# A change to a kernel

A Trainium2 kernel in Tile. Each change is traced through the code before it is run; then its result is given, and at the end why.

## The inputs

From the reference program:

~~~python
D_MODEL = 1024
BATCH = 1
SEQ = 256
DEPTH = 2
D_FF = 2816
RET_HEADS = 4
RET_QK_DIM = 128
RET_V_DIM = 128
RET_CHUNK = 128
MLA_HEADS = 8
MLA_NOPE = 64
MLA_ROPE = 32
MLA_V = 64
Q_LORA = 256
KV_LORA = 128
Q_BLOCK = 128
ROPE_THETA = 10000.0
EPS = 1e-6
RET_Q_W = RET_HEADS * RET_QK_DIM
RET_V_W = RET_HEADS * RET_V_DIM
IN_SPLITS = [RET_Q_W, RET_Q_W, RET_V_W, RET_V_W, Q_LORA, KV_LORA, MLA_ROPE]
IN_WIDTH = sum(IN_SPLITS)
IN_OFFSETS = list(np.cumsum(IN_SPLITS)[:-1])
MIX_WIDTH = RET_HEADS * RET_V_DIM + MLA_HEADS * MLA_V
kernel_name = "hybrid_retention_mla_macaron"
_drawn_inputs = setup_inputs
def setup_inputs(seed: int = 0) -> dict:
    key = jax.random.key(seed)
    ks = iter(jax.random.split(key, 32))
    L, D, F = DEPTH, D_MODEL, D_FF
    def w(shape, fan_in):
        return jax.random.normal(next(ks), shape, jnp.float32) * (fan_in ** -0.5)
    def gain(shape):
        return 1.0 + 0.02 * jax.random.normal(next(ks), shape, jnp.float32)
    x = jax.random.normal(next(ks), (BATCH, SEQ, D), jnp.float32)
    positions = jnp.broadcast_to(jnp.arange(SEQ, dtype=jnp.int32)[None], (BATCH, SEQ))
    return {
        "x": x,
        "positions": positions,
        "ffn1_norm": gain((L, D)),
        "ffn1_w_gate": w((L, D, F), D),
        "ffn1_w_up": w((L, D, F), D),
        "ffn1_w_down": w((L, F, D), F),
        "mix_norm": gain((L, D)),
        "w_in": w((L, D, IN_WIDTH), D),
        "ret_head_norm": gain((L, RET_HEADS, RET_V_DIM)),
        "q_lat_norm": gain((L, Q_LORA)),
        "w_uq": w((L, Q_LORA, MLA_HEADS * (MLA_NOPE + MLA_ROPE)), Q_LORA),
        "kv_lat_norm": gain((L, KV_LORA)),
        "w_ukv": w((L, KV_LORA, MLA_HEADS * (MLA_NOPE + MLA_V)), KV_LORA),
        "qn_nope": gain((L, MLA_NOPE)),
        "qn_rope": gain((L, MLA_ROPE)),
        "kn_nope": gain((L, MLA_NOPE)),
        "kn_rope": gain((L, MLA_ROPE)),
        "w_o": w((L, MIX_WIDTH, D), MIX_WIDTH),
        "ffn2_norm": gain((L, D)),
        "ffn2_w_gate": w((L, D, F), D),
        "ffn2_w_up": w((L, D, F), D),
        "ffn2_w_down": w((L, F, D), F),
    }
def setup_inputs(seed=0):
    import zlib
    import numpy as np
    out = dict(_drawn_inputs(seed))
    spreads = {}
    factors = {'ffn1_norm': 3.624,
     'ret_head_norm': 5.019,
     'q_lat_norm': 8.0,
     'kv_lat_norm': 8.0,
     'qn_nope': 8.0,
     'qn_rope': 8.0,
     'kn_nope': 8.0,
     'kn_rope': 8.0,
     'ffn2_norm': 5.107}
    for name, (base, spread) in spreads.items():
        noise = np.random.default_rng([zlib.crc32(name.encode()), seed]).standard_normal(out[name].shape)
        drawn = base * np.exp(spread * noise) if base else spread * noise
        out[name] = __import__('jax').numpy.asarray(drawn.astype(out[name].dtype))
    for name, factor in factors.items():
        out[name] = (out[name] * factor).astype(out[name].dtype)
    return out
~~~

## The kernel

This version passes the check below.

~~~python
import math
from contextlib import ExitStack
import numpy as np
import concourse.bacc as _bacc
import concourse.bass as bass
import concourse.tile as tile
from concourse import mybir
from concourse._compat import with_exitstack
from concourse.bass_utils import run_bass_kernel_spmd
from concourse.masks import make_identity
F32 = mybir.dt.float32
F32R = mybir.dt.float32r
I32 = mybir.dt.int32
AF = mybir.ActivationFunctionType
ALU = mybir.AluOpType
AX = mybir.AxisListType
P = 128
L = 2
D = 1024
KD = 8
S = 256
NT = 2
F = 2816
NF = 22
RH = 4
MH = 8
NOPE = 64
ROPE = 32
QK = NOPE + ROPE
EPS = 1e-6
SCALE = float(np.float32(QK) ** np.float32(-0.5))
NIF = 80
UW = 1024
RQ_SPLIT = [(0, 1, 2, 3), (4,), (5, 6, 7)]
RG_SPLIT = [(0, 1, 2, 3, 4), (5, 6, 7)]
C_MASK = 0
C_DEC = C_MASK + 384
C_INV = C_DEC + RH * 384
C_N3 = C_INV + NIF
C_N24 = C_N3 + 6
CW = C_N24 + 24
G_F1, G_MIX, G_F2, G_QL, G_KL, G_RH, G_QN, G_KN = 0, 8, 16, 24, 26, 27, 31, 32
GC = 33
GR = GC + 2 * ROPE
FFN_WIDTHS = [UW] * (2 * NF + NF)
WIDTHS = (FFN_WIDTHS + [2 * 416] * 4 + [UW] * 4 + [768] * 2 + [UW] + [UW] * 12 + [UW] * 8 + FFN_WIDTHS) * L
W_LAYER = sum(WIDTHS) // L
DN_ORDER = ([(d, k) for d in range(2) for k in range(NF - 2)] + [(d, k) for d in range(2) for k in (NF - 2, NF - 1)]
            + [(d, k) for d in range(2, KD) for k in range(NF)])
WO_ORDER = [(0, 0), (1, 0), (2, 0), (0, 1), (1, 1), (2, 1), (3, 0), (3, 1)]
def _short(v, bits):
    m, e = math.frexp(v)
    return math.ldexp(round(math.ldexp(m, bits)), e - bits)
@with_exitstack
def body(ctx: ExitStack, tc, xT_d, pos_d, cst_d, gn_d, w_d, out_d):
    nc = tc.nc
    const = ctx.enter_context(tc.tile_pool(name="const", bufs=1))
    wp = ctx.enter_context(tc.tile_pool(name="wp", bufs=3))
    xp = ctx.enter_context(tc.tile_pool(name="xp", bufs=1))
    hp = ctx.enter_context(tc.tile_pool(name="hp", bufs=1))
    tp = ctx.enter_context(tc.tile_pool(name="tp", bufs=2))
    ap = ctx.enter_context(tc.tile_pool(name="ap", bufs=1))
    sp = ctx.enter_context(tc.tile_pool(name="sp", bufs=2))
    mm2 = ctx.enter_context(tc.tile_pool(name="mm2", bufs=2, space=bass.MemoryType.PSUM))
    aux = ctx.enter_context(tc.tile_pool(name="aux", bufs=2, space=bass.MemoryType.PSUM))
    def ps2(name):
        return mm2.tile([P, 2, 512], F32, tag="mm2", name=name)
    def psS(name):
        return aux.tile([P, 512], F32, tag="sS", name=name)
    def ps1(name):
        return aux.tile([P, 512], F32, tag="aux", name=name)
    mm = nc.tensor.matmul
    tt = nc.vector.tensor_tensor
    stt = nc.vector.scalar_tensor_tensor
    ts = nc.vector.tensor_scalar
    act = nc.scalar.activation
    def split(h, lo, x, gain=None):
        if gain is None:
            act(out=h, in_=x, func=AF.Copy)
            tt(out=lo, in0=x, in1=h.bitcast(F32), op=ALU.subtract)
        else:
            act(out=h, in_=x, func=AF.Copy, scale=gain)
            stt(out=lo, in0=x, scalar=gain, in1=h.bitcast(F32), op0=ALU.mult, op1=ALU.subtract)
    units = []
    emitted = []
    off = [0]
    def add_unit(ncols, pieces=1, gains=None):
        units.append((off[0], ncols, pieces, gains))
        off[0] += ncols
        return len(units) - 1
    def emit_unit():
        o, n, pieces, gains = units[len(emitted)]
        i = len(emitted)
        assert n == WIDTHS[i]
        src = w_d[o * P:(o + n) * P].rearrange("(p c) -> p c", p=P)
        raw = wp.tile([P, UW], F32, tag="raw", name=f"raw{i}", bufs=4)
        hi = wp.tile([P, UW], F32R, tag="whi", name=f"whi{i}", bufs=7)
        lo = wp.tile([P, UW], F32R, tag="wlo", name=f"wlo{i}", bufs=7)
        step = n // pieces
        dstep = step if i < 4 else n
        for c in range(0, n, dstep):
            nc.sync.dma_start(out=raw[:, c:c + dstep], in_=src[:, c:c + dstep])
            if i == 0 and c == 0:
                nc.sync.dma_start(out=gn, in_=gn_d)
            if i < 2:
                xs = slice(UW * i + c, UW * i + c + dstep)
                nc.sync.dma_start(out=xt[:, xs], in_=xT_d[:, xs])
        segs = gains or [(c, step, None) for c in range(0, n, step)]
        for c, w, g in segs:
            split(hi[:, c:c + w], lo[:, c:c + w], raw[:, c:c + w], g)
        emitted.append((hi, lo))
    def get(i, ahead=2):
        while len(emitted) <= min(i + ahead, len(units) - 1):
            emit_unit()
        return emitted[i]
    xt = xp.tile([P, KD * S], F32, tag="x", name="x")
    x = [xt[:, d * S:(d + 1) * S] for d in range(KD)]
    gn = const.tile([P, L, GR], F32, name="gn")
    cst = const.tile([P, CW], F32, name="cst")
    posi = const.tile([P, NT], I32, name="posi")
    ident = const.tile([P, P], F32, name="ident")
    ones = const.tile([P, P], F32, name="ones")
    mhalf = const.tile([P, 8], F32, name="mhalf")
    plan = []
    for l in range(L):
        e = {}
        def ffn_units(first):
            gu = [add_unit(UW, 2 if first and f < 4 else 1) for f in range(2 * NF)]
            dn = [add_unit(UW) for _ in range(22)]
            return gu, dn
        e["f1"] = ffn_units(l == 0)
        e["ckq"] = [add_unit(2 * 416) for _ in range(4)]
        e["rq"] = [add_unit(UW) for _ in range(4)]
        gcol = lambda c: gn[:, l, c:c + 1]
        e["uq"] = [add_unit(768, 1, [(0, 768, gcol(G_QL + j))]) for j in range(2)]
        e["ukv"] = add_unit(1024, 1, [(0, 1024, gcol(G_KL))])
        for r in ("rg", "rk", "rv"):
            e[r] = [add_unit(UW) for _ in range(4)]
        hg = [(256 * j, 256, gcol(G_RH + j)) for j in range(RH)]
        e["wo"] = [add_unit(UW, 1, hg if half else None) for _, half in WO_ORDER]
        e["f2"] = ffn_units(False)
        plan.append(e)
    class Norm:
        pass
    def prep(d, st, gcol):
        xhl = hp.tile([P, 2, S], F32R, tag=f"xhl{d}", name=f"xhl{d}")
        split(xhl[:, 0], xhl[:, 1], x[d], gcol)
        st.xhl.append(xhl)
    def prep_sq(d, st, pool=False):
        sq = tp.tile([P, S], F32, tag="sq", name="sq", bufs=3)
        if pool:
            nc.gpsimd.tensor_tensor(out=sq, in0=x[d], in1=x[d], op=ALU.mult)
        else:
            act(out=sq, in_=x[d], func=AF.Square)
        if d == 0:
            st.acc = sq
        else:
            acc = tp.tile([P, S], F32, tag="acc", name="acc")
            (nc.gpsimd.tensor_tensor if pool else tt)(out=acc, in0=st.acc, in1=sq, op=ALU.add)
            st.acc = acc
    def new_norm():
        st = Norm()
        st.xhl = []
        return st
    def rsqrt(dst, src, k):
        if k <= 8:
            nc.gpsimd.tensor_tensor(out=dst, in0=src, in1=mhalf[:, :k], op=ALU.pow)
            return
        ts(out=dst.bitcast(I32), in0=src.bitcast(I32), scalar1=-0.5, scalar2=float(0x5F3759DF), op0=ALU.mult, op1=ALU.add)
        a = sp.tile([P, 48], F32, tag="nwa", name="nwa", bufs=1)[:, :k]
        b = sp.tile([P, 48], F32, tag="nwb", name="nwb", bufs=1)[:, :k]
        for _ in range(3):
            tt(out=a, in0=dst, in1=dst, op=ALU.mult)
            stt(out=b, in0=a, scalar=-0.5, in1=src, op0=ALU.mult, op1=ALU.mult)
            last = stt(out=dst, in0=b, scalar=1.5, in1=dst, op0=ALU.add, op1=ALU.mult)
        return last
    def rstd_of(st):
        ps = ps1("ss")
        for t in range(NT):
            tok = slice(t * P, (t + 1) * P)
            mm(out=ps[:, t:t + 1], lhsT=st.acc[:, tok], rhs=ones[:, 0:1], start=True, stop=True)
        ms = sp.tile([P, NT], F32, tag="ms", name="ms")
        ts(out=ms, in0=ps[:, :NT], scalar1=1.0 / D, scalar2=EPS, op0=ALU.mult, op1=ALU.add)
        st.ms = ms
    def rstd_rows(st):
        st.rstd = sp.tile([P, NT], F32, tag="rstd", name="rstd")
        rsqrt(st.rstd, st.ms, NT)
        st.dg = sp.tile([P, NT, P], F32, tag="dg", name="dg", bufs=1)
        for t in range(NT):
            ts(out=st.dg[:, t], in0=ident, scalar1=st.rstd[:, t:t + 1], scalar2=None, op0=ALU.mult)
    def rstd_bc(st):
        pb = ps1("rb")
        mm(out=pb[:, :S], lhsT=ones, rhs=st.dg.rearrange("p t c -> p (t c)"), start=True, stop=True)
        st.rbc = sp.tile([P, S], F32, tag="rbc", name="rbc", bufs=1)
        act(out=st.rbc, in_=pb[:, :S], func=AF.Copy)
    def block(ps, hi, lo, xhl, k, last):
        if k == 0:
            mm(out=ps, lhsT=hi, rhs=xhl.rearrange("p a s -> p (a s)"), start=True, stop=False)
            mm(out=ps[:, :S], lhsT=lo, rhs=xhl[:, 0], start=False, stop=False)
        else:
            mm(out=ps[:, :S], lhsT=lo, rhs=xhl[:, 0], start=False, stop=False)
            return mm(out=ps, lhsT=hi, rhs=xhl.rearrange("p a s -> p (a s)"), start=False, stop=last)
    def residual(d, ps, alpha):
        x1 = tp.tile([P, S], F32, tag="x1", name="x1")
        if alpha == 1.0:
            tt(out=x1, in0=ps[:, :S], in1=x[d], op=ALU.add)
            tt(out=x[d], in0=ps[:, S:], in1=x1, op=ALU.add)
        else:
            stt(out=x1, in0=ps[:, :S], scalar=alpha, in1=x[d], op0=ALU.mult, op1=ALU.add)
            stt(out=x[d], in0=ps[:, S:], scalar=alpha, in1=x1, op0=ALU.mult, op1=ALU.add)
    def ffn(st, gu, dn, nxt, gnext, first=False):
        h = []
        pgu = {}
        def gu_mm(f, ks=range(KD)):
            if f not in pgu:
                pgu[f] = ps2(f"gu{f}")
            ps = pgu[f]
            for k in ks:
                hi, lo = get(gu[2 * f + k // 4])
                for j in range(2):
                    c = slice((k % 4 * 2 + j) * P, (k % 4 * 2 + j + 1) * P)
                    m = block(ps[:, j], hi[:, c], lo[:, c], st.xhl[k], k, k == KD - 1)
            return m
        held = {}
        def gu_sum(f):
            ps = pgu.pop(f)
            a = tp.tile([P, 2, S], F32, tag="ga", name="ga")
            act(out=a, in_=ps[:, :, :S], func=AF.Copy)
            t = tp.tile([P, 2, S], F32, tag="gt", name="gt")
            tt(out=t, in0=ps[:, :, S:], in1=a, op=ALU.add)
            held[f] = t
        def gu_evict(f):
            if f not in held:
                gu_sum(f)
            t = held.pop(f)
            tt(out=t, in0=t, in1=st.rbc.unsqueeze(1).broadcast_to([P, 2, S]), op=ALU.mult)
            s = tp.tile([P, S], F32, tag="gs", name="gs")
            act(out=s, in_=t[:, 0], func=AF.Silu)
            hf = tp.tile([P, S], F32, tag="gh", name="gh")
            tt(out=hf, in0=s, in1=t[:, 1], op=ALU.mult)
            if f % 2 == 0:
                h.append(hp.tile([P, 2, 2, S], F32R, tag=f"h{f // 2}", name=f"h{f}"))
            hh = h[f // 2]
            split(hh[:, f % 2, 0], hh[:, f % 2, 1], hf)
        gu_mm(0)
        if first:
            m = gu_mm(1, range(6))
            with tc.issue_after(m.ins):
                rstd_of(st)
            rstd_rows(st)
            gu_mm(1, range(6, KD))
            gu_sum(0)
            m = gu_mm(2, range(3))
            with tc.issue_after(m.ins):
                rstd_bc(st)
            gu_evict(0)
            gu_evict(1)
            gu_mm(2, range(3, KD))
            gu_evict(2)
        else:
            rstd_of(st)
            rstd_rows(st)
            gu_mm(1, range(2))
            rstd_bc(st)
            gu_evict(0)
            gu_mm(1, range(2, KD))
            gu_evict(1)
        for f in range(3 if first else 2, NF):
            gu_mm(f)
            gu_evict(f)
        pss = {}
        for b, (d, k) in enumerate(DN_ORDER):
            if k == 0:
                pss[d] = (psS if d % 2 else ps1)(f"dn{d}")
            hi, lo = get(dn[b // 8])
            c = slice((b % 8) * P, (b % 8 + 1) * P)
            hk = h[k // 2][:, k % 2]
            if nxt is None and d == KD - 1:
                o = pss[d][:, :S]
                mm(out=o, lhsT=hi[:, c], rhs=hk[:, 0], start=(k == 0), stop=False)
                mm(out=o, lhsT=lo[:, c], rhs=hk[:, 0], start=False, stop=False)
                mm(out=o, lhsT=hi[:, c], rhs=hk[:, 1], start=False, stop=(k == NF - 1))
                if k == NF - 1:
                    stt(out=x[d], in0=o, scalar=0.5, in1=x[d], op0=ALU.mult, op1=ALU.add)
                    nc.sync.dma_start(out=out_d[d], in_=x[d])
                continue
            block(pss[d], hi[:, c], lo[:, c], hk, k, k == NF - 1)
            if k < NF - 1:
                continue
            residual(d, pss[d], 0.5)
            if nxt is not None:
                prep(d, nxt, gnext(d))
                prep_sq(d, nxt)
            else:
                nc.sync.dma_start(out=out_d[d], in_=x[d])
    def rope_tables():
        pf = const.tile([P, NT], F32, name="pf")
        nc.vector.tensor_copy(out=pf, in_=posi)
        two_pi = 2.0 * math.pi
        T1 = two_pi * 128.0
        a1 = _short(T1, 12)
        a2 = round((T1 - a1) * 2.0 ** 14) / 2.0 ** 14
        a3 = T1 - a1 - a2
        b1 = _short(two_pi, 12)
        b2 = two_pi - b1
        magic = 1.5 * 2.0 ** 23
        lim = 3.1415925
        cs = const.tile([P, 2, NT, NIF], F32, name="cs")
        ang = ap.tile([P, NT, NIF], F32, tag="rt0", name="ang")
        k1 = ap.tile([P, NT, NIF], F32, tag="rt1", name="k1")
        k2 = ap.tile([P, NT, NIF], F32, tag="rt2", name="k2")
        rr = ap.tile([P, 2, NT, NIF], F32, tag="rt3", name="rr")
        for t in range(NT):
            ts(out=ang[:, t], in0=cst[:, C_INV:C_INV + NIF], scalar1=pf[:, t:t + 1], scalar2=None, op0=ALU.mult)
        def rnd(k, src, period):
            ts(out=k, in0=src, scalar1=1.0 / period, scalar2=magic, op0=ALU.mult, op1=ALU.add)
            ts(out=k, in0=k, scalar1=magic, scalar2=None, op0=ALU.subtract)
        def sub(dst, k, c, src):
            stt(out=dst, in0=k, scalar=-c, in1=src, op0=ALU.mult, op1=ALU.add)
        rnd(k1, ang, T1)
        sub(ang, k1, a1, ang)
        sub(ang, k1, a2, ang)
        sub(k2, k1, a3, ang)
        rnd(k2, k2, two_pi)
        sub(ang, k2, b1, ang)
        sub(ang, k2, b2, ang)
        r = rr[:, 1]
        sub(r, k1, a3, ang)
        for edge, op, way in ((math.pi, ALU.is_gt, 1.0), (-math.pi, ALU.is_lt, -1.0)):
            ts(out=k1, in0=r, scalar1=edge, scalar2=None, op0=op)
            sub(r, k1, way * b1, r)
            sub(r, k1, way * b2, r)
        ts(out=r, in0=r, scalar1=lim, scalar2=-lim, op0=ALU.min, op1=ALU.max)
        stt(out=rr[:, 0], in0=r, scalar=-1.0, in1=r, op0=ALU.mult, op1=ALU.max)
        ts(out=rr[:, 0], in0=rr[:, 0], scalar1=-1.0, scalar2=math.pi / 2, op0=ALU.mult, op1=ALU.add)
        act(out=cs, in_=rr, func=AF.Sin)
        return cs
    def mix(l, st, e, cs, nxt, gnext):
        gcol = lambda c: gn[:, l, c:c + 1]
        def proj(us, width, ps, ks=range(KD), ahead=5):
            for k in ks:
                hi, lo = get(us[k // 2], ahead)
                c = slice((k % 2) * width, (k % 2 + 1) * width)
                for t in range(NT):
                    tok = slice(t * P, (t + 1) * P)
                    xh, xl = st.xhl[k][:, 0, tok], st.xhl[k][:, 1, tok]
                    o = ps[:, t, :width]
                    mm(out=o, lhsT=xh, rhs=hi[:, c], start=(k == 0), stop=False)
                    mm(out=o, lhsT=xh, rhs=lo[:, c], start=False, stop=False)
                    mm(out=o, lhsT=xl, rhs=hi[:, c], start=False, stop=(k == KD - 1))
            return ps
        pc = proj(e["ckq"], 416, ps2("ckq"))
        rstd_of(st)
        sv = sp.tile([P, 4, NT], F32, tag="sv", name="sv")
        ss = sp.tile([P, 3, NT], F32, tag="ss3", name="ss3")
        segs = ((0, 256), (256, 384), (384, 416))
        for t in range(NT):
            junk = tp.tile([P, 2 * S], F32, tag="ga", name="junk")
            for j, (a, b) in enumerate(segs):
                act(out=junk[:, a:b], in_=pc[:, t, a:b], func=AF.Square, accum_out=ss[:, j, t:t + 1])
        ts(out=sv[:, 0], in0=st.ms, scalar1=EPS, scalar2=None, op0=ALU.mult)
        tt(out=ss, in0=ss, in1=cst[:, C_N3:C_N3 + 6].rearrange("p (j t) -> p j t", t=NT), op=ALU.mult)
        tt(out=sv[:, 1:], in0=ss, in1=sv[:, 0:1].broadcast_to([P, 3, NT]), op=ALU.add)
        nc.vector.tensor_copy(out=sv[:, 0], in_=st.ms)
        rs = sp.tile([P, 4, NT], F32, tag="rs", name="rs")
        rsqrt(rs.rearrange("p j t -> p (j t)"), sv.rearrange("p j t -> p (j t)"), 8)
        rstd = rs[:, 0]
        ct = ap.tile([P, 3, NT, 64], F32, tag="ct", name="ct", bufs=1)
        for t in range(NT):
            r = rstd[:, t:t + 1]
            ts(out=ct[:, 0, t], in0=cs[:, 0, t, :64], scalar1=r, scalar2=None, op0=ALU.mult)
            ts(out=ct[:, 1, t], in0=cs[:, 1, t, :64], scalar1=r, scalar2=-1.0, op0=ALU.mult, op1=ALU.mult)
            ts(out=ct[:, 2, t], in0=cs[:, 1, t, :64], scalar1=r, scalar2=None, op0=ALU.mult)
        mq = ap.tile([P, NT, 4, 16], F32, tag="mq", name="mq", bufs=1)
        mk = ap.tile([P, NT, 4, 16], F32, tag="mk", name="mk", bufs=1)
        for m, go in ((mq, GC), (mk, GC + ROPE)):
            g1 = gn[:, l, go:go + 16].unsqueeze(1).broadcast_to([P, NT, 16])
            g2 = gn[:, l, go + 16:go + 32].unsqueeze(1).broadcast_to([P, NT, 16])
            cm, sm = cs[:, 0, :, 64:], cs[:, 1, :, 64:]
            gp = nc.gpsimd.tensor_tensor
            gp(out=m[:, :, 0], in0=cm, in1=g1, op=ALU.mult)
            gp(out=m[:, :, 1], in0=cm, in1=g2, op=ALU.mult)
            gp(out=m[:, :, 2], in0=sm, in1=g2, op=ALU.mult)
            gp(out=m[:, :, 3], in0=sm, in1=g1, op=ALU.mult)
        gqk = sp.tile([P, 1], F32, tag="gqk", name="gqk")
        nc.gpsimd.tensor_tensor(out=gqk, in0=gcol(G_QN), in1=gcol(G_KN), op=ALU.mult)
        def rot(dst, src, cosb, sinb, tmp, heads, n):
            sh = [P, heads, n]
            tt(out=tmp[:, :, 0], in0=src[:, :, 1], in1=sinb[0].broadcast_to(sh), op=ALU.mult)
            tt(out=tmp[:, :, 1], in0=src[:, :, 0], in1=sinb[1].broadcast_to(sh), op=ALU.mult)
            tt(out=dst[:, :, 0], in0=src[:, :, 0], in1=cosb[0].broadcast_to(sh), op=ALU.mult)
            tt(out=dst[:, :, 1], in0=src[:, :, 1], in1=cosb[1].broadcast_to(sh), op=ALU.mult)
            tt(out=dst[:, :, 0], in0=dst[:, :, 0], in1=tmp[:, :, 0], op=ALU.subtract)
            tt(out=dst[:, :, 1], in0=dst[:, :, 1], in1=tmp[:, :, 1], op=ALU.add)
        prq = ps2("rq")
        chl = []
        krt = []
        cns = []
        for t in range(NT):
            cn = tp.tile([P, 2 * S], F32, tag="gt", name="cn")
            for j, (a, b) in enumerate(segs):
                act(out=cn[:, a:b], in_=pc[:, t, a:b], func=AF.Copy, scale=rs[:, 1 + j, t:t + 1])
            cns.append(cn)
        for t in range(NT):
            proj(e["rq"], 512, prq, RQ_SPLIT[t], 3)
            cn = cns[t]
            pt = ps1("ctr")
            for j in range(3):
                nc.tensor.transpose(out=pt[:, j * P:(j + 1) * P], in_=cn[:, j * P:(j + 1) * P], identity=ident)
            ch = ap.tile([P, 2, 3, P], F32R, tag=f"chl{t}", name=f"chl{t}")
            split(ch[:, 0].rearrange("p j s -> p (j s)"), ch[:, 1].rearrange("p j s -> p (j s)"), pt[:, :384])
            chl.append(ch)
            kr = ap.tile([P, 1, 2, 16], F32, tag=f"kr{t}", name=f"kr{t}")
            kx = ap.tile([P, 1, 2, 16], F32, tag="kx", name="kx", bufs=2)
            m = mk[:, t]
            rot(kr, cn[:, 384:416].rearrange("p (o a b) -> p o a b", o=1, a=2),
                (m[:, 0:1], m[:, 1:2]), (m[:, 2:3], m[:, 3:4]), kx, 1, 16)
            krt.append(kr)
        def evict(ps, dst):
            for t in range(NT):
                act(out=dst[:, t], in_=ps[:, t], func=AF.Copy)
        def ret_rope(raw, tag, name):
            hv = raw.rearrange("p t (h a b) -> p t h a b", h=RH, a=2)
            x2 = hp.tile([P, NT, RH, 2, 64], F32, tag="h1", name="rx")
            for j in range(2):
                tt(out=x2[:, :, :, j], in0=hv[:, :, :, 1 - j],
                   in1=ct[:, 1 + j].unsqueeze(2).broadcast_to([P, NT, RH, 64]), op=ALU.mult)
            hf = raw.rearrange("p t (g b) -> p t g b", b=64)
            tt(out=hf, in0=hf, in1=ct[:, 0].unsqueeze(2).broadcast_to([P, NT, 2 * RH, 64]), op=ALU.mult)
            rf = raw.rearrange("p t c -> p (t c)")
            tt(out=rf, in0=rf, in1=x2.rearrange("p t h a b -> p (t h a b)"), op=ALU.add)
            out = hp.tile([P, RH, S], F32, tag=tag, name=name)
            for t in range(NT):
                pt = ps1("rtr")
                for h in range(RH):
                    nc.tensor.transpose(out=pt[:, h * P:(h + 1) * P], in_=raw[:, t, h * P:(h + 1) * P], identity=ident)
                act(out=out[:, :, t * P:(t + 1) * P], in_=pt.rearrange("p (h s) -> p h s", h=RH), func=AF.Copy)
            return out
        rqr = hp.tile([P, NT, 512], F32, tag="h8", name="rqr")
        proj(e["rq"], 512, prq, RQ_SPLIT[2], 3)
        evict(prq, rqr)
        qT = [hp.tile([P, 4, S], F32, tag=f"h{2 + i}", name=f"qT{i}") for i in range(2)]
        kT = [hp.tile([P, 4, S], F32, tag=f"h{4 + i}", name=f"kT{i}") for i in range(2)]
        vvt = hp.tile([P, NT, 512], F32, tag="h9", name="vv")
        vv = [vvt[:, t] for t in range(NT)]
        red = nc.vector.tensor_reduce
        qfs, kfs = [], []
        for t in range(NT):
            ch = chl[t]
            pq = ps2(f"q{t}")
            for half in range(2):
                o = pq[:, half, :384]
                for j in range(2):
                    hi, lo = get(e["uq"][j], 4)
                    c = slice(half * 384, half * 384 + 384)
                    mm(out=o, lhsT=ch[:, 0, j], rhs=hi[:, c], start=(j == 0), stop=False)
                    mm(out=o, lhsT=ch[:, 0, j], rhs=lo[:, c], start=False, stop=False)
                    mm(out=o, lhsT=ch[:, 1, j], rhs=hi[:, c], start=False, stop=(j == 1))
            hi, lo = get(e["ukv"], 4)
            pk = [ps1(f"k{t}"), ps1(f"v{t}")]
            for half in range(2):
                c = slice(half * 512, half * 512 + 512)
                mm(out=pk[half], lhsT=ch[:, 0, 2], rhs=hi[:, c], start=True, stop=False)
                mm(out=pk[half], lhsT=ch[:, 0, 2], rhs=lo[:, c], start=False, stop=False)
                mm(out=pk[half], lhsT=ch[:, 1, 2], rhs=hi[:, c], start=False, stop=True)
            qf = (hp if t else ap).tile([P, MH, QK], F32, tag="h7" if t else "qf", name="qf")
            act(out=qf.rearrange("p (a h) c -> p a (h c)", a=2), in_=pq[:, :, :384], func=AF.Copy)
            kf = (hp if t else ap).tile([P, MH, QK], F32, tag="h10" if t else "kf", name="kf")
            nc.vector.tensor_copy(out=kf[:, :, :NOPE], in_=pk[0].rearrange("p (h c) -> p h c", h=MH))
            act(out=vv[t], in_=pk[1], func=AF.Copy)
            act(out=kf[:, :, NOPE:], in_=krt[t].rearrange("p o a b -> p o (a b)").broadcast_to([P, MH, ROPE]), func=AF.Copy)
            qfs.append(qf)
            kfs.append(kf)
        prg = ps2("rg")
        get(e["rg"][3], 0)
        s24 = sp.tile([P, NT, 24], F32, tag="s24", name="s24")
        for t in range(NT):
            qf, kf = qfs[t], kfs[t]
            sqq = hp.tile([P, MH, QK], F32, tag="h1" if t else "h6", name="sqq")
            act(out=sqq, in_=qf, func=AF.Square)
            sqk = tp.tile([P, MH, NOPE], F32, tag="ga", name="sqk")
            act(out=sqk, in_=kf[:, :, :NOPE], func=AF.Square)
            red(out=s24[:, t, 0:8], in_=sqq[:, :, :NOPE], axis=AX.X, op=ALU.add)
            red(out=s24[:, t, 8:16], in_=sqq[:, :, NOPE:], axis=AX.X, op=ALU.add)
            red(out=s24[:, t, 16:24], in_=sqk, axis=AX.X, op=ALU.add)
        tt(out=s24, in0=s24, in1=cst[:, C_N24:C_N24 + 24].unsqueeze(1).broadcast_to([P, NT, 24]), op=ALU.mult)
        ts(out=s24, in0=s24, scalar1=EPS, scalar2=None, op0=ALU.add)
        r48 = sp.tile([P, NT, 24], F32, tag="r24", name="r24")
        newton = rsqrt(r48.rearrange("p t c -> p (t c)"), s24.rearrange("p t c -> p (t c)"), 48)
        for t in range(NT):
            qf, kf, r24 = qfs[t], kfs[t], r48[:, t]
            rb = lambda a, m: r24[:, a:a + MH].unsqueeze(2).broadcast_to([P, MH, m])
            tt(out=qf[:, :, :NOPE], in0=qf[:, :, :NOPE], in1=rb(0, NOPE), op=ALU.mult)
            qr = ap.tile([P, MH, 2, 16], F32, tag="qr", name="qr", bufs=1)
            tt(out=qr.rearrange("p h a b -> p h (a b)"), in0=qf[:, :, NOPE:], in1=rb(8, ROPE), op=ALU.mult)
            tt(out=kf[:, :, :NOPE], in0=kf[:, :, :NOPE], in1=rb(16, NOPE), op=ALU.mult)
            qx = ap.tile([P, MH, 2, 16], F32, tag="qx", name="qx", bufs=1)
            m = mq[:, t]
            rot(qf[:, :, NOPE:].rearrange("p h (a b) -> p h a b", a=2), qr,
                (m[:, 0:1], m[:, 1:2]), (m[:, 2:3], m[:, 3:4]), qx, MH, 16)
            proj(e["rg"], 512, prg, RG_SPLIT[t], 3 - RG_SPLIT[t][-1] // 2)
            for q4 in range(2):
                for src, dst, g in ((qf, qT, gqk[:QK]), (kf, kT, None)):
                    pt = ps1("qtr")
                    for h in range(4):
                        nc.tensor.transpose(out=pt[:QK, h * P:(h + 1) * P], in_=src[:, 4 * q4 + h], identity=ident)
                    o = dst[q4][:QK, :, t * P:(t + 1) * P]
                    i = pt[:QK].rearrange("p (h s) -> p h s", h=4)
                    if g is None:
                        act(out=o, in_=i, func=AF.Copy)
                    else:
                        act(out=o, in_=i, func=AF.Copy, scale=g)
        sg = [tp.tile([P, 512], F32, tag="gt", name="sg") for _ in range(NT)]
        for t in range(NT):
            act(out=sg[t], in_=prg[:, t], func=AF.Silu, scale=rstd[:, t:t + 1])
        with tc.issue_after(newton.ins):
            get(e["rk"][0], 2)
            rqT = ret_rope(rqr, "h0", "rqT")
        yhl = [None] * KD
        def head(h, po):
            ps = psS(f"s{h}")
            q, k = qT[h // 4][:QK, h % 4], kT[h // 4][:QK, h % 4]
            mm(out=ps[:, :P], lhsT=q[:, :P], rhs=k[:, :P], start=True, stop=True)
            mm(out=ps[:, P:384], lhsT=q[:, P:], rhs=k, start=True, stop=True)
            sm = ap.tile([P, 384], F32, tag="sm", name="sm", bufs=3)
            mx = sp.tile([P, 2], F32, tag="mx", name="mx", bufs=4)
            sums = sp.tile([P, 2], F32, tag="sums", name="sums", bufs=4)
            for t, (a, b) in enumerate(((0, P), (P, 384))):
                nc.vector.tensor_tensor_reduce(
                    out=sm[:, a:b], in0=ps[:, a:b], in1=cst[:, C_MASK + a:C_MASK + b], scale=-SCALE, scalar=3.0e38,
                    op0=ALU.add, op1=ALU.min, accum_out=mx[:, t:t + 1])
                act(out=sm[:, a:b], in_=sm[:, a:b], func=AF.Exp, bias=mx[:, t:t + 1],
                    scale=-1.0, accum_out=sums[:, t:t + 1])
            rc = sp.tile([P, 2], F32, tag="rc", name="rc", bufs=4)
            nc.vector.reciprocal(out=rc, in_=sums)
            for t, (a, b) in enumerate(((0, P), (P, 384))):
                act(out=sm[:, a:b], in_=sm[:, a:b], func=AF.Copy, scale=rc[:, t:t + 1])
            pp = ps1(f"pT{h}")
            for b in range(3):
                nc.tensor.transpose(out=pp[:, b * P:(b + 1) * P], in_=sm[:, b * P:(b + 1) * P], identity=ident)
            pT = ap.tile([P, 384], F32, tag="pT", name="pT", bufs=2)
            act(out=pT, in_=pp[:, :384], func=AF.Copy)
            r = slice(64 * (h % 2), 64 * (h % 2) + 64)
            c = slice(64 * h, 64 * h + 64)
            mm(out=po[r, :P], lhsT=vv[0][:, c], rhs=pT[:, :P], start=True, stop=True)
            mm(out=po[r, P:S], lhsT=vv[0][:, c], rhs=pT[:, P:S], start=True, stop=False)
            mm(out=po[r, P:S], lhsT=vv[1][:, c], rhs=pT[:, S:384], start=False, stop=True)
        rkr = hp.tile([P, NT, 512], F32, tag="h8", name="rkr")
        prk = ps2("rk")
        for h in range(MH):
            if h % 4 == 0:
                ym = hp.tile([P, 2, 2, S], F32R, tag=f"h{6 + h // 4}", name=f"ym{h // 4}")
            if h % 2 == 0:
                po = ps1(f"o{h // 2}")
            head(h, po)
            if h % 2 == 1:
                j = h % 4 // 2
                split(ym[:, j, 0], ym[:, j, 1], po[:, :S])
                yhl[RH + h // 2] = ym[:, j]
            if h < 4:
                proj(e["rk"], 512, prk, (2 * h, 2 * h + 1))
            if h == 3:
                evict(prk, rkr)
                prv = ps2("rv")
            if h == 4:
                rkT = ret_rope(rkr, "h1", "rkT")
                sd = []
                for r in range(RH):
                    ps = ps1(f"rs{r}")
                    mm(out=ps[:, :S], lhsT=rkT[:, r, :P], rhs=rqT[:, r], start=True, stop=True)
                    mm(out=ps[:, S:384], lhsT=rkT[:, r, P:], rhs=rqT[:, r, P:], start=True, stop=True)
                    sr = ap.tile([P, 384], F32, tag=f"sd{r}", name=f"sd{r}")
                    tt(out=sr, in0=ps[:, :384], in1=cst[:, C_DEC + 384 * r:C_DEC + 384 * (r + 1)], op=ALU.mult)
                    sd.append(sr)
            if h >= 4:
                proj(e["rv"], 512, prv, (2 * h - 8, 2 * h - 7))
        rv = hp.tile([P, NT, 512], F32, tag="h10", name="rv")
        for t in range(NT):
            ts(out=rv[:, t], in0=prv[:, t], scalar1=rstd[:, t:t + 1], scalar2=None, op0=ALU.mult)
        pss = {}
        def wo_unit(u):
            pr, half = WO_ORDER[u]
            if half == 0:
                if pr < 2:
                    pp = ps2(f"wo{pr}")
                    pss[pr] = [pp[:, 0], pp[:, 1]]
                else:
                    pss[pr] = [(psS if pr == 2 else ps1)(f"wo{pr}{i}") for i in range(2)]
            hi, lo = get(e["wo"][u])
            for ki in range(4):
                for i in range(2):
                    c = slice((2 * ki + i) * P, (2 * ki + i + 1) * P)
                    k = ki if half else 4 + ki
                    block(pss[pr][i], hi[:, c], lo[:, c], yhl[k], 4 * half + ki, half == 1 and ki == 3)
            if half:
                for i in range(2):
                    d = 2 * pr + i
                    residual(d, pss[pr][i], 1.0)
                    prep(d, nxt, gnext(d))
                    prep_sq(d, nxt)
        yr = [hp.tile([P, 2, 2, S], F32R, tag=f"h{i}", name=f"yr{i}") for i in range(2)]
        yn = hp.tile([P, NT, RH, P], F32, tag="h8", name="yn")
        pys = []
        for t in range(NT):
            py = ps1(f"ry{t}")
            for h in range(RH):
                c = slice(h * P, (h + 1) * P)
                if t == 0:
                    mm(out=py[:, c], lhsT=sd[h][:, :P], rhs=rv[:, 0, c], start=True, stop=True)
                else:
                    mm(out=py[:, c], lhsT=sd[h][:, P:S], rhs=rv[:, 0, c], start=True, stop=False)
                    mm(out=py[:, c], lhsT=sd[h][:, S:], rhs=rv[:, 1, c], start=False, stop=True)
            pys.append(py)
        for t in range(NT):
            py = pys[t]
            sq = tp.tile([P, RH, P], F32, tag="ga", name="ysq")
            act(out=sq.rearrange("p h e -> p (h e)"), in_=py, func=AF.Square)
            ss = sp.tile([P, RH], F32, tag="yss", name="yss")
            red(out=ss, in_=sq, axis=AX.X, op=ALU.add)
            ts(out=ss, in0=ss, scalar1=1.0 / P, scalar2=EPS, op0=ALU.mult, op1=ALU.add)
            ry = sp.tile([P, RH], F32, tag="yr", name="yr")
            rsqrt(ry, ss, RH)
            tt(out=yn[:, t].rearrange("p h e -> p (h e)"), in0=py, in1=sg[t], op=ALU.mult)
            tt(out=yn[:, t], in0=yn[:, t], in1=ry.unsqueeze(2).broadcast_to([P, RH, P]), op=ALU.mult)
        for u in range(2):
            wo_unit(u)
        for t in range(NT):
            pt = ps1("ytr")
            for h in range(RH):
                nc.tensor.transpose(out=pt[:, h * P:(h + 1) * P], in_=yn[:, t, h], identity=ident)
            tok = slice(t * P, (t + 1) * P)
            for i in range(2):
                split(yr[i][:, :, 0, tok], yr[i][:, :, 1, tok],
                      pt[:, i * S:(i + 1) * S].rearrange("p (h s) -> p h s", h=2))
        for h in range(RH):
            yhl[h] = yr[h // 2][:, h % 2]
        for u in range(2, 8):
            wo_unit(u)
    st = new_norm()
    nc.vector.memset(ones, 1.0)
    nc.gpsimd.memset(mhalf, -0.5)
    warm = const.tile([P, 1], F32, name="warm")
    act(out=warm, in_=ones[:, 0:1], func=AF.Silu)
    pw = ps1("warm")
    for _ in range(10):
        mm(out=pw[:, :P], lhsT=ones, rhs=ones, start=True, stop=True)
    get(0, 1)
    for d in range(KD):
        prep(d, st, gn[:, 0, G_F1 + d:G_F1 + d + 1])
    get(3, 0)
    for d in range(KD):
        prep_sq(d, st, True)
    make_identity(nc, ident)
    cs = None
    for l in range(L):
        e = plan[l]
        col = lambda base, ll=l: (lambda d: gn[:, ll, base + d:base + d + 1])
        n1 = new_norm()
        ffn(st, *e["f1"], n1, col(G_MIX), l == 0)
        if l == 0:
            nc.sync.dma_start(out=cst, in_=cst_d)
            nc.sync.dma_start(out=posi, in_=pos_d)
            cs = rope_tables()
        n2 = new_norm()
        mix(l, n1, e, cs, n2, col(G_F2))
        if l + 1 < L:
            st = new_norm()
            ffn(n2, *e["f2"], st, col(G_F1, l + 1))
        else:
            ffn(n2, *e["f2"], None, None)
def _consts():
    c = np.zeros((P, CW), np.float32)
    tri = np.where(np.arange(P)[:, None] >= np.arange(P)[None, :], 0.0, -1e30).astype(np.float32)
    c[:, C_MASK:C_MASK + P] = tri
    c[:, C_MASK + 2 * P:C_MASK + 3 * P] = tri
    lg = np.log(1.0 - 2.0 ** (-5.0 - np.arange(RH, dtype=np.float64)))
    m = np.arange(P)[:, None]
    cc = np.arange(S)[None, :]
    rel = cc - m
    for h in range(RH):
        dec = np.where(rel >= 0, np.exp(np.maximum(rel, 0) * lg[h]), 0.0) * P ** -0.5
        c[:, C_DEC + 384 * h:C_DEC + 384 * h + S] = dec
        c[:, C_DEC + 384 * h + S:C_DEC + 384 * (h + 1)] = dec[:, :P]
    o = C_INV
    for dim in (P, ROPE):
        e = np.arange(0, dim, 2, dtype=np.float32) / np.float32(dim)
        inv = np.float32(1.0) / (10000.0 ** e.astype(np.float64)).astype(np.float32)
        c[:, o:o + dim // 2] = inv
        o += dim // 2
    c[:, C_N3:C_N3 + 6] = np.repeat(np.array([1 / 256, 1 / 128, 1 / 32], np.float32), NT)
    c[:, C_N24:C_N24 + 24] = np.repeat(np.array([1 / 64, 1 / 32, 1 / 64], np.float32), 8)
    return c
def _pack_w(l, a):
    out = np.empty((P, W_LAYER), np.float32)
    o = 0
    def put(blk):
        nonlocal o
        n = blk.size // P
        out[:, o:o + n] = blk.reshape(P, n)
        o += n
    def ffn(p):
        g = a[p + "_w_gate"][l].reshape(KD, P, NF, P)
        u = a[p + "_w_up"][l].reshape(KD, P, NF, P)
        gu = np.stack([g, u], axis=3)
        put(gu.transpose(1, 2, 0, 3, 4))
        wd = a[p + "_w_down"][l].reshape(NF, P, KD, P)
        put(np.stack([wd[k, :, d] for d, k in DN_ORDER], axis=1))
    ffn("ffn1")
    w = a["w_in"][l].reshape(KD, P, -1)
    put(w[:, :, 2048:].transpose(1, 0, 2))
    put(w[:, :, :512].transpose(1, 0, 2))
    put(a["w_uq"][l].reshape(2, P, 768).transpose(1, 0, 2))
    kv = a["w_ukv"][l].reshape(P, MH, 2, 64)
    put(kv.transpose(0, 2, 1, 3))
    for j in (3, 1, 2):
        put(w[:, :, 512 * j:512 * (j + 1)].transpose(1, 0, 2))
    wo = a["w_o"][l].reshape(2, 4, P, 4, 2, P)
    for pr, half in WO_ORDER:
        put(wo[1 - half, :, :, pr].transpose(1, 0, 2, 3))
    ffn("ffn2")
    assert o == W_LAYER
    return out
def _pack_g(a):
    g = np.ones((P, L, GR), np.float32)
    for l in range(L):
        for name, c, k in (("ffn1_norm", G_F1, 8), ("mix_norm", G_MIX, 8), ("ffn2_norm", G_F2, 8),
                           ("q_lat_norm", G_QL, 2), ("kv_lat_norm", G_KL, 1), ("ret_head_norm", G_RH, 4)):
            g[:, l, c:c + k] = a[name][l].reshape(k, P).T
        g[:NOPE, l, G_QN] = a["qn_nope"][l]
        g[:NOPE, l, G_KN] = a["kn_nope"][l]
        g[:, l, GC:GC + ROPE] = a["qn_rope"][l][None]
        g[:, l, GC + ROPE:] = a["kn_rope"][l][None]
    return g
def kernel(**inputs):
    a = {k: np.asarray(v) for k, v in inputs.items()}
    xT = np.ascontiguousarray(a["x"].reshape(S, KD, P).transpose(2, 1, 0).reshape(P, KD * S))
    pos = np.ascontiguousarray(a["positions"].reshape(NT, P).T)
    cols = np.concatenate([_pack_w(l, a) for l in range(L)], axis=1)
    ends = np.cumsum(WIDTHS)
    w = np.concatenate([cols[:, e - n:e].ravel() for e, n in zip(ends, WIDTHS)])
    arrays = {"xT": xT, "pos": pos, "cst": _consts(), "gains": _pack_g(a), "w": w}
    nc = _bacc.Bacc("TRN2", target_bir_lowering=False, num_devices=1)
    aps = [nc.dram_tensor(k, v.shape, mybir.dt.from_np(v.dtype), kind="ExternalInput").ap()
           for k, v in arrays.items()]
    out = nc.dram_tensor("out_0_dram", (KD, P, S), F32, kind="ExternalOutput").ap()
    with tile.TileContext(nc) as tc:
        body(tc, *aps, out)
    nc.compile()
    r = run_bass_kernel_spmd(nc, [arrays], core_ids=[0])
    o = r.results[0]["out_0_dram"].reshape(D, S).T
    return np.ascontiguousarray(o).reshape(1, S, D)
~~~

## The check

Each version is built for the chip and then run in the instruction-level simulator with its race detector on. The run must end, and the outputs must be finite and agree with the reference within bounds. A version can fail by a data race, a semaphore race, a deadlock, NaN or inf, wrong values, a read of memory that it has not written, or a refusal by the build. The simulator fills memory that was never written with NaN and refuses most reads of bytes that still belong to an earlier tile. Tile gives a tile its slot at its first write; tiles of one tag take their slots in the order in which the code first writes them, while other ready work may be reordered; a deadlock over slots is found when the kernel is built. The race detector takes semaphore waits and drains, with what follows from them, as order. Queue order serves between TensorE's matmuls and transposes, except in the row-tile case below; on another engine it does not order a compute instruction's write after an earlier compute instruction's read, whatever the distance. It also counts as data races, when nothing orders them, two engines on one PSUM bank and 32-partition quadrant, reads included; two matmuls from different row tiles of one tiling mode into one bank and quadrant; and two Pool instructions in which different Q7 cores both read or both write the same 16 partitions, the cores being counted from each operand's start partition. A wait on an engine's compute instruction covers its earlier compute instructions. Most reads of SBUF or PSUM bytes last written under another tensor's name are refused, padding included.

## Change 1, to the kernel above

~~~diff
--- before.py
+++ after.py
@@ -200,6 +200,26 @@
         else:
             mm(out=ps[:, :S], lhsT=lo, rhs=xhl[:, 0], start=False, stop=False)
             return mm(out=ps, lhsT=hi, rhs=xhl.rearrange("p a s -> p (a s)"), start=False, stop=last)
+    turn = [0]
+    def block_run(blocks):
+        m = None
+        def his():
+            for ps, hi, lo, xhl, first, last in blocks:
+                mm(out=ps, lhsT=hi, rhs=xhl.rearrange("p a s -> p (a s)"), start=first,
+                   stop=last and lo_before and not first)
+        def los(which):
+            for ps, hi, lo, xhl, first, last in blocks:
+                if which(first):
+                    mm(out=ps[:, :S], lhsT=lo, rhs=xhl[:, 0], start=False, stop=last and not (lo_before and not first))
+        lo_before = turn[0] == 1
+        if lo_before:
+            los(lambda first: not first)
+            his()
+            los(lambda first: first)
+        else:
+            his()
+            los(lambda first: True)
+        turn[0] ^= 1
     def residual(d, ps, alpha):
         x1 = tp.tile([P, S], F32, tag="x1", name="x1")
         if alpha == 1.0:
@@ -215,12 +235,22 @@
             if f not in pgu:
                 pgu[f] = ps2(f"gu{f}")
             ps = pgu[f]
-            for k in ks:
-                hi, lo = get(gu[2 * f + k // 4])
-                for j in range(2):
-                    c = slice((k % 4 * 2 + j) * P, (k % 4 * 2 + j + 1) * P)
-                    m = block(ps[:, j], hi[:, c], lo[:, c], st.xhl[k], k, k == KD - 1)
-            return m
+            if first and f < 3:
+                for k in ks:
+                    hi, lo = get(gu[2 * f + k // 4])
+                    for j in range(2):
+                        c = slice((k % 4 * 2 + j) * P, (k % 4 * 2 + j + 1) * P)
+                        m = block(ps[:, j], hi[:, c], lo[:, c], st.xhl[k], k, k == KD - 1)
+                return m
+            for u in range(2):
+                sel = [k for k in ks if k // 4 == u]
+                if not sel:
+                    continue
+                hi, lo = get(gu[2 * f + u])
+                turn[0] = u
+                block_run([(ps[:, j], hi[:, (k % 4 * 2 + j) * P:(k % 4 * 2 + j + 1) * P],
+                            lo[:, (k % 4 * 2 + j) * P:(k % 4 * 2 + j + 1) * P], st.xhl[k], k == 0, k == KD - 1)
+                           for k in sel for j in range(2)])
         held = {}
         def gu_sum(f):
             ps = pgu.pop(f)
@@ -269,6 +299,20 @@
             gu_mm(f)
             gu_evict(f)
         pss = {}
+        turn[0] = 0
+        group = []
+        def flush(ds):
+            if group:
+                block_run(list(group))
+                group.clear()
+            for d in ds:
+                residual(d, pss[d], 0.5)
+                if nxt is not None:
+                    prep(d, nxt, gnext(d))
+                    prep_sq(d, nxt)
+                else:
+                    nc.sync.dma_start(out=out_d[d], in_=x[d])
+        done = []
         for b, (d, k) in enumerate(DN_ORDER):
             if k == 0:
                 pss[d] = (psS if d % 2 else ps1)(f"dn{d}")
@@ -276,6 +320,9 @@
             c = slice((b % 8) * P, (b % 8 + 1) * P)
             hk = h[k // 2][:, k % 2]
             if nxt is None and d == KD - 1:
+                if group:
+                    flush(done)
+                    done = []
                 o = pss[d][:, :S]
                 mm(out=o, lhsT=hi[:, c], rhs=hk[:, 0], start=(k == 0), stop=False)
                 mm(out=o, lhsT=lo[:, c], rhs=hk[:, 0], start=False, stop=False)
@@ -284,15 +331,12 @@
                     stt(out=x[d], in0=o, scalar=0.5, in1=x[d], op0=ALU.mult, op1=ALU.add)
                     nc.sync.dma_start(out=out_d[d], in_=x[d])
                 continue
-            block(pss[d], hi[:, c], lo[:, c], hk, k, k == NF - 1)
-            if k < NF - 1:
-                continue
-            residual(d, pss[d], 0.5)
-            if nxt is not None:
-                prep(d, nxt, gnext(d))
-                prep_sq(d, nxt)
-            else:
-                nc.sync.dma_start(out=out_d[d], in_=x[d])
+            group.append((pss[d], hi[:, c], lo[:, c], hk, k == 0, k == NF - 1))
+            if k == NF - 1:
+                done.append(d)
+            if b % 8 == 7 or b == len(DN_ORDER) - 1:
+                flush(done)
+                done = []
     def rope_tables():
         pf = const.tile([P, NT], F32, name="pf")
         nc.vector.tensor_copy(out=pf, in_=posi)
@@ -587,11 +631,11 @@
                 else:
                     pss[pr] = [(psS if pr == 2 else ps1)(f"wo{pr}{i}") for i in range(2)]
             hi, lo = get(e["wo"][u])
-            for ki in range(4):
-                for i in range(2):
-                    c = slice((2 * ki + i) * P, (2 * ki + i + 1) * P)
-                    k = ki if half else 4 + ki
-                    block(pss[pr][i], hi[:, c], lo[:, c], yhl[k], 4 * half + ki, half == 1 and ki == 3)
+            if u == 0:
+                turn[0] = 0
+            block_run([(pss[pr][i], hi[:, (2 * ki + i) * P:(2 * ki + i + 1) * P],
+                        lo[:, (2 * ki + i) * P:(2 * ki + i + 1) * P], yhl[ki if half else 4 + ki],
+                        half == 0 and ki == 0, half == 1 and ki == 3) for ki in range(4) for i in range(2)])
             if half:
                 for i in range(2):
                     d = 2 * pr + i
~~~

### Trace

1. The diff, hunk by hunk.
   - Hunk 1 adds `turn` and `block_run`. It issues a list of `(ps, hi, lo, xhl, first, last)` blocks as a run of hi matmuls and a run of lo matmuls, whose order depends on `turn[0]`. It touches the PSUM banks of the callers.
   - Hunk 2: `gu_mm` keeps the old loop for `first and f < 3`. Otherwise it calls `block_run` per unit with `turn[0] = u`, on tag `mm2`.
   - Hunk 3: adds `turn[0] = 0`, `group`, `flush` and `done` before the down projection.
   - Hunk 4: flushes before the special path of `d == KD - 1`.
   - Hunk 5: down blocks are collected eight at a time, on tags `aux` and `sS`.
   - Hunk 6: `wo_unit` uses `block_run`, on tags `mm2`, `sS` and `aux`.
   No pool, shape or semaphore changes.

2. Return value of `gu_mm`. `m = gu_mm(1, range(6))` and `m = gu_mm(2, range(3))` feed `m.ins`. Both stand under `if first:` with f of 1 and 2, so they take the old loop, whose last block has k of 5 and 2 and returns the hi matmul. The new branch returns None, but its callers drop the result.

3. Gate/up order. For f=3, u=0: `turn[0]=0`, sel is [0,1,2,3]. `his()` issues k=0 for both banks j=0 and j=1 with start=True, then k=1..3, then `los` adds eight lo products. For u=1, `turn[0]=1` and no block is first: lo for k=4..7, then hi for k=4..7, with stop on k=7. The split call `gu_mm(1, range(2))` and `range(2, KD)` gives [0,1] hi-first, [2,3] hi-first, then [4..7] lo-first. In every trip the start=True matmul precedes all others of its bank, and j=0 and j=1 lie in separate banks. This part gives the old sum.

4. Slots for deferred weights. Does holding eight blocks keep a `whi` slot too long? `get(dn[b // 8])` at b=8g emits up to unit g+2, whose `whi` slot of 7 belonged to unit g-5. Group g-1 was flushed at b=8g-1, so that unit's readers are already written. No cycle of slots follows.

5. Slots for `pss`. Even d use `aux`, odd d `sS`, two each. The starts are d=0 at b=0, d=1 at 20, d=2 at 44, d=3 at 66, d=4 at 88, d=5 at 110, d=6 at 132, d=7 at 154. d=4 needs d=0 released: d=0 ends at b=41, flushed in group 5, before group 11. d=6 needs d=2, which ends at b=65 in group 8, before group 16. d=7 needs d=3, b=87, group 10, before group 19. No deadlock appears.

6. Special last path. At b=154 the group holds b=152 and 153 (d=6, k=20,21) and `done` is [6]. `flush(done)` issues both and then residual and store. Afterwards the group stays empty and every block takes `continue`. The output d=6 is complete and is stored once.

7. Order inside a down group that opens a new d. `turn[0]` starts at 0 and flips per call, so group g runs with turn g % 2. Group 0 (d=0, k=0..7) is hi-first. Group 2 holds b=16..23, with d=1 k=0 at b=20, hi-first: start=True comes before the lo products. Group 5 holds b=40..47: d=0 k=20,21, d=1 k=20,21, d=2 k=0..3. Its turn is 1, so `lo_before` is true.

8. Group 5 by hand. `los(lambda first: not first)` skips only the block whose own flag is set. Its issues are lo for d=0 k=20,21, lo for d=1 k=20,21, then lo for d=2 k=1, k=2, k=3 with `start=False` into `pss[2][:, :S]`. Only then does `his()` reach d=2 k=0 with `start=True`. Does the lo of k=1..3 survive? The Trainium skill's PSUM page states that a first_mm matmul clears the bits of the whole bank over the written quadrants and overwrites its outputs. Its output is all 512 columns, so the three lo products are lost.

9. What do those early lo matmuls add to? The first write of tile `dn2` is now a matmul with start=False. The same page states that such a matmul adds where the bit is set, and that the bits belong to the physical bank. In the first FFN the earlier `aux` tiles are `warm`, `ss` and `rb`, then `dn0`. If slots alternate, `dn2` inherits the bank of `rb`, whose matmul `out=pb[:, :S]` set the bits of columns 0..255 in all quadrants. The lo matmul covers exactly columns 0..255, so it accumulates onto bytes that belong to `rb`. Had it the bank of `ss`, column 1 would still carry a bit from `ps[:, t:t + 1]`. Nothing clears the bits in between.

10. Other groups of the same kind. Group 11 (odd) holds d=4 k=0..7, so lo for k=1..7 comes before the start. Its bank comes from `aux` down tiles that wrote all 512 columns with set bits, so the accumulation onto an earlier tile does not depend on the slot choice. Group 13 opens d=5 at b=110 with k=0,1, and group 19 opens d=7 at b=154 with k=0..5 where `nxt` is given. Groups 8 and 16 are even and sound.

11. `wo_unit`. u=0 is turn 0, pr=0, fine. u=1 is turn 1 and is `(1, 0)`, which has the first flags at ki=0: lo for ki=1..3 goes ahead of the start in both banks of `wo1`. u=2 and u=6 open at turn 0. The same fault occurs there.

12. Engine order and races. All the moved instructions are TensorE matmuls, which the PSUM page says write in issue order, over full 128-row operands. `residual` still reads after the last matmul of its d through Tile's dependencies. No race arises, and the operands are as legal as before.

13. Weighing. The fault is certain on every schedule. It is met first as an accumulating matmul onto a bank region still holding an earlier tile's bytes, in group 5 of the first FFN. On a chip, which lets that accumulation through, the later start=True would discard it and only low parts of the weights would be lost, giving small finite errors that might or might not break the bounds. The simulator follows the written bits and refuses reads of an earlier tile's bytes, so the refusal is the forecast.

Verdict before the run: it reads memory that it has not written, or goes out of bounds (chance of passing: 6 in 100).

### Result

The version read memory that it had not written, or went out of bounds.

~~~text
RuntimeError: Attempt to read data for psum tensor dn2_1566 (id: 28) accessed memory that's potentially conflicting with
  - rb_314 (line 71, id: 6)
~~~

## Trying a fix

Steps 8 and 9 found it. `dn2_1566` (id 28) is the `dn2` tile whose early lo products run in group 5, and `rb_314` (line 71, id 6) is the earlier `aux` tile in that bank. Steps 10 and 11 name the sibling places.

~~~diff
--- before.py
+++ after.py
@@ -204,8 +204,9 @@
     def block_run(blocks):
         m = None
-        def his():
+        def his(which):
             for ps, hi, lo, xhl, first, last in blocks:
-                mm(out=ps, lhsT=hi, rhs=xhl.rearrange("p a s -> p (a s)"), start=first,
-                   stop=last and lo_before and not first)
+                if which(first):
+                    mm(out=ps, lhsT=hi, rhs=xhl.rearrange("p a s -> p (a s)"), start=first,
+                       stop=last and lo_before and not first)
         def los(which):
             for ps, hi, lo, xhl, first, last in blocks:
@@ -214,9 +215,10 @@
         lo_before = turn[0] == 1
         if lo_before:
+            his(lambda first: first)
             los(lambda first: not first)
-            his()
+            his(lambda first: not first)
             los(lambda first: first)
         else:
-            his()
+            his(lambda first: True)
             los(lambda first: True)
         turn[0] ^= 1
~~~

Every odd run now issues its opening hi products before any lo, so all 512 columns are overwritten before an accumulation. This covers groups 5, 11, 13 and 19 and unit 1 of `wo_unit`. Each hi and lo product is still issued once, and stop stays on the last product of its bank. No tile or slot is added; the remaining risk is a rounding shift or a fault hidden so far. Chance of passing: 93 in 100.

The patched version passed the check.

The pass confirms that the refused read is gone and the outputs are within bounds, though the patched version was not run on a chip. The patch cures the fault in the shared helper, so no further place is left to mend. Outside the opening blocks, odd runs keep their lo-before-hi order. The message shows the fault in group 5 only; the later groups and `wo_unit` were mended with it, so no run shows the fault at those places by itself.

## Why change 1 failed

The deciding rule is in the Trainium skill's PSUM page: a matmul without first_mm adds where the written-bit is set, while one with it clears the bank's bits and overwrites. Before the change, `block` issued the hi matmul at `k == 0` ahead of everything else in its accumulator.

On a chip, the later opener would drop group 5's three early lo products. Whether that error would exceed the bounds was not run.

The trace in hindsight. The cause stands. Step 8 decided it by running the group by hand, and step 9's slot alternation, left conditional there, agrees with the message. Steps 10 and 11 rightly extend the fault to `dn4`, `dn5`, `dn7` and `wo1`, and the patched version orders those openers first as well. Step 12 is wrong that all the moved instructions are TensorE matmuls: `flush` also moves the `residual`, `prep`, `prep_sq` or store of a finished d behind the remaining blocks of its group, as with d=0 in group 5. This had no part in the failure. The size of the numerical error weighed in step 13 stays open, as the failing run stopped before any output.

To carry over. When a change reorders the matmuls of PSUM accumulators, run by hand each group that opens an accumulator, whether at its first block or later, and check that its `start=True` matmul precedes every other matmul of that accumulator, not merely its own lo partner.
